# A change to a kernel

A Trainium2 kernel in raw Bass. Each change is traced through the code before it is run; then its result is given, and at the end why.

## The inputs

From the reference program:

~~~python
D_MODEL = 1024
BATCH = 1
SEQ = 256
DEPTH = 1
HEAD_DIM = 64
NSA_HEADS = 8
NSA_KV_HEADS = 2
NSA_GROUP = NSA_HEADS // NSA_KV_HEADS
SB_HEADS = 8
CMP_BLOCK = 32
CMP_STRIDE = 16
CMP_HIDDEN = HEAD_DIM
SEL_BLOCK = 64
SEL_TOPK = 16
WINDOW = 512
NSA_QBLOCK = 64
SB_QBLOCK = 128
N_BUCKETS = 32
MAX_DISTANCE = 128
D_FF = 4 * D_MODEL
EPS = 1e-6
FORCED_BONUS = 1e4
NEG_BLOCK = -1e9
NEG_LOGIT = -1e30
Q_A_W = NSA_HEADS * HEAD_DIM
KV_A_W = NSA_KV_HEADS * HEAD_DIM
GATE_A_W = NSA_HEADS * 3
SB_W = SB_HEADS * HEAD_DIM
IN_SPLITS = (Q_A_W, KV_A_W, KV_A_W, KV_A_W, KV_A_W, KV_A_W, KV_A_W, GATE_A_W, SB_W, SB_W, SB_W, D_MODEL, D_MODEL)
IN_WIDTH = Q_A_W + 6 * KV_A_W + GATE_A_W + 3 * SB_W + 2 * D_MODEL
MEM_LEN = 256
CHUNK = 128
SG_GROUPS = 8
SG_GROUP_DIM = 64
SG_WIDTH = SG_GROUPS * SG_GROUP_DIM
MLA_HEADS = 8
MLA_NOPE = 64
MLA_ROPE = 32
MLA_V = 64
MLA_QK = MLA_NOPE + MLA_ROPE
MLA_Q_RANK = 384
MLA_KV_RANK = 256
MLA_WIDTH = MLA_HEADS * MLA_V
MEM_HEADS = 4
COL_U = 0
def setup_inputs(seed=0):
    out = dict(first_inputs(seed))
    for name, value in second_inputs(seed + 1).items():
        if name != "x":
            out[name + "_2"] = value
    return out
def setup_inputs(seed=0):
    import zlib
    import numpy as np
    out = dict(_drawn_inputs(seed))
    spreads = {}
    factors = {'rel_bias': 3.27,
     'norm1_g': 8.0,
     'norm2_g': 5.325,
     'cmp_k_w1': 3.374,
     'cmp_k_w2': 3.211,
     'q_norm_g': 8.0,
     'k_norm_g': 8.0,
     'ffn1_norm_2': 2.901,
     'mix_norm_2': 2.846,
     'b_gate_2': 21.573,
     'sg_ln_g_2': 39.058,
     'sg_ln_b_2': 64.0,
     'mla_cq_norm_2': 8.0,
     'mla_ckv_norm_2': 8.0,
     'mla_q_norm_2': 8.0,
     'mla_k_norm_2': 8.0,
     'mem_norm_2': 8.0,
     'mem_q_norm_2': 8.0,
     'mem_k_norm_2': 8.0,
     'ffn2_norm_2': 10.623,
     'sg_b_2': 6.536}
    for name, (base, spread) in spreads.items():
        noise = np.random.default_rng([zlib.crc32(name.encode()), seed]).standard_normal(out[name].shape)
        drawn = base * np.exp(spread * noise) if base else spread * noise
        out[name] = __import__('jax').numpy.asarray(drawn.astype(out[name].dtype))
    for name, factor in factors.items():
        out[name] = (out[name] * factor).astype(out[name].dtype)
    return out
~~~

## The kernel

This version passes the check below. Parts that the changes do not touch are left out, as marked.

~~~python
from contextlib import ExitStack
import numpy as np
import concourse.bass as bass
from concourse import mybir
F32 = mybir.dt.float32
F32R = mybir.dt.float32r
I32 = mybir.dt.int32
ACT = mybir.ActivationFunctionType
ALU = mybir.AluOpType
AX = mybir.AxisListType
P = 128
T = 256
TT = T // P
# ... lines 14 to 20 left out
N_CMP = 15
# ... lines 22 to 25 left out
HALVES = 4
# ... lines 27 to 135 left out
def shape_constants():
# ... lines 137 to 150 left out
    m[MAT["spread"]] = ((k == q) | (k == N_CMP + 1)) & (q < N_CMP)
# ... lines 152 to 170 left out
    sees = np.stack([i >= CMP_STRIDE * 2 - 1, i >= 0])
    return m, buckets, {"angle": angle, "phase": phase, "sees_a_block": sees, "eps": np.full((1, P), EPS)}
def plan_psum(proj, attn, long):
    where, used = {}, [0] * 8
    for names, banks in ((proj, [0, 1, 2]), (attn, [3, 4, 5, 6]), (long, [7])):
        for n, name in enumerate(names):
            b = banks[n % len(banks)]
            assert name not in where, name
            where[name] = (b, used[b])
            used[b] += 1
    return where
def proj_names():
    out = ["mem_ss", "mem_k0", "mem_k1", "x_ss", "mem_k2", "mem_k3", "bias"]
    out += ["ada0a", "ada0b", "ada1a", "ada1b", "mem_v0", "mem_v1"]
    out += ["vsw0", "vsw1", "vsb0", "vsb1", "ga", "kc", "vc", "ks", "kw"]
    out += [f"qa{b}" for b in range(4)] + [f"kb{b}" for b in range(4)] + [f"qb{b}" for b in range(4)]
    out += ["ada2a", "ada2b", "cmp_hid_k", "cmp_hid_v", "ada3a", "ada3b", "ma0", "cmp_turn_k", "cmp_turn_v"]
    out += ["ga_turn", "ma1", "cmp_out_k", "cmp_out_v", "ma2", "ma3", "ma4", "ma5", "ada4a", "ada4b", "ma6", "ma7"]
    out += ["mb0", "ada5a", "ada5b"] + [f"mb{b}" for b in range(1, 8)]
    for m in range(KD):
        out += [f"up_nsa{m}", f"up_sb{m}"]
    out += [f"mix{m}" for m in range(KD)]
    out += [f"w1_{m}" for m in range(KF)] + [f"w2_{m}" for m in range(KD)]
    def swiglu(p):
        return [f"{p}{w}{m}" for m in range(KF2) for w in "gu"] + [f"{p}d{m}" for m in range(KD)]
    out += swiglu("f1")
    out += [f"cq{b}" for b in range(3)] + [f"ckv{b}" for b in range(2)] + ["kr"] + [f"qm{b}" for b in range(4)]
    out += ["kr_rot"]
    out += [f"uq{h}" for h in range(8)] + [f"uk{b}" for b in range(4)] + ["uv0", "uv1", "sv0", "sv1"]
    out += [f"su{b}" for b in range(4)]
    out += [f"gate{b}" for b in range(24)]
    for m in range(KD):
        out += [f"br_a{m}", f"br_b{m}", f"br_c{m}"]
    out += [f"mix2_{m}" for m in range(KD)]
    out += swiglu("f2")
    return out
def attn_names():
    out = [f"ss_mem_k{b}" for b in range(4)]
    out += [f"ss_{n}" for n in ("ks", "kw", "qa0", "qa1", "qa2", "qa3")]
# ... lines 210 to 216 stand in the diff
    out += [f"ss_uq{h}" for h in range(8)] + [f"ss_uk{h}" for h in range(8)]
    out += ["mla0"]
    for h in range(8):
        out += [f"mla{h + 1}" if h < 7 else "mem0", f"mlat{h}"]
    for h in range(4):
        out += [f"mem{h + 1}"] * (h < 3) + [f"memt{h}"]
    out += [f"sg{b}{c}" for b in range(4) for c in range(TT)]
    return out
def long_names():
    out = [f"sbo{b}" for b in range(4)] + [f"nsao{b}" for b in range(4)] + ["x1_ss", "x2_ss", "x3_ss"]
    out += [f"mlao{b}" for b in range(4)] + [f"memo{b}" for b in range(4)] + ["x4_ss"]
    return out
ROW_MEM, ROW_X, ROW_1, ROW_2, ROW_3, ROW_4 = range(6)
def build(nc, stream, ada, x_t, mem_t, cols_d, mats_d, buckets_d, table_d, pos_d, cmp_w2_d,
          cmp_pos_d, sg_w_d, sg_b_d, sg_ln_d, out_t):
    n_slots = stream.shape[0]
    where = plan_psum(proj_names(), attn_names(), long_names())
    with ExitStack() as ctx:
        def sb(name, shape, dt=F32):
            return ctx.enter_context(nc.sbuf_tensor(name, shape, dt))
        def sem(name):
            return ctx.enter_context(nc.semaphore(name))
        psum = [ctx.enter_context(nc.psum_tensor(f"bank{b}", [P, 512], F32)) for b in range(8)]
        rounded_view = {}
        def sb_split(name, shape):
            first = -(-nc.sbuf_base // 32) * 32
            t = sb(name, shape)
            rounded_view[t.name] = nc.alloc_sbuf_tensor_at(name + "_rounded", shape, F32R, offset=first)
            return t
        def R(ap):
            return bass.AP(rounded_view[ap.tensor.name], ap.offset, ap.ap)
        def flat(t):
            return t.rearrange("p a b -> p (a b)")
        def flat4(t):
            return t.rearrange("p a b c d -> p (a b c d)")
        ring = sb_split("ring", [P, RING * SLOT * P])
        rounded = sb_split("rounded", [P, HALVES * SLOT * P])
        ada_ring = sb("ada_ring", [P, ADA_RING, D])
        ada_acc = sb_split("ada_acc", [P, 2, D])
# ... lines 256 to 280 left out
        bias_steps = wide[0:8, 8:23, :].rearrange("h a b -> h (a b)").rearrange("h (t c) -> h t c", c=N_CMP)
# ... lines 282 to 287 left out
        mem_v = sb("mem_v", [P, TT, 512])
# ... lines 289 to 291 left out
        vcat = sb("vcat", [P, TT, 2, 2, P])
# ... lines 293 to 295 left out
        pair_v = sb("pair_v", [P, TT, 8, P])
        bias_cmp = sb("bias_cmp", [P, 8, TT, N_CMP])
# ... lines 298 to 301 left out
        gate_tanh = sb("gate_tanh", [P, TT, 24])
# ... lines 303 to 310 left out
        sg_v = flat4(vcat[:, :, :, :, :])[:, 0:1024].rearrange("p (t c) -> p t c", t=TT)
        stats = sb("stats", [P, 2, 4, 6])
        turned = sb("turned", [P, 2, 2, 512])
        turned_c = turned[0:16, :, :, 384:512]
        kc_ext = flat(turned[:, 0, :, :])[:, 0:576].rearrange("p (w t) -> p w t", w=2)
        gate_raw = turned[0:24, 1, 0, 0:T]
        row_squares = turned[:, :, :, :].rearrange("p a b c -> p (a b c)").rearrange("p (k t) -> p k t", t=T)
# ... lines 318 to 324 left out
        sg_stat = sb("sg_stat", [P, TT, 12])
# ... lines 326 to 359 left out
        def evacuated(eng, name):
            b, k = where[name]
            eng.wait_ge(bank_free[b], k + 1)
# ... lines 363 to 382 left out
        def bank(name):
            return psum[where[name][0]]
        def free(ins, name):
            ins.then_inc(bank_free[where[name][0]], 1)
# ... lines 387 to 400 left out
        def _(sp):
# ... lines 402 to 416 left out
            evacuated(sp, "mem_ss")
# ... lines 418 to 428 left out
            for m in range(KD):
                evacuated(sp, f"f2d{m}")
# ... lines 431 to 433 left out
        def _(pe):
# ... lines 435 to 437 left out
            def claim(name):
                b, k = where[name]
                if k:
                    pe.wait_ge(bank_free[b], k)
                return psum[b]
            def done(ins, name):
                ins.then_inc(bank_full[where[name][0]], 1)
                slot_at[name] = max(at["chunk"] - 1, 0) // SLOT
# ... lines 446 to 467 left out
            def project(name, k, rhs, ready=None):
                ps = claim(name)
# ... lines 470 to 478 left out
                done(ins, name)
            def project_first(name, rhs, row):
                ps = claim(name)
# ... lines 482 to 494 left out
                done(ins, name)
            def project_tokens(names, k, lhs, width):
                ps = [claim(n) for n in names]
                hi, lo = lhs
                for i in range(k):
                    chunk = at["chunk"]
                    w_hi, w_lo = take(width // P)
                    for t in range(TT):
# ... lines 503 to 508 left out
                        if i == k - 1:
                            done(ins, names[t])
            def sum_squares(name, matrix, n=1):
                ps = claim("ss_" + name)
# ... lines 513 to 517 left out
                done(ins, "ss_" + name)
            def sum_gathered(name, row):
                ps = claim(name)
# ... lines 521 to 523 left out
                done(mm(ps[:, 0:T], mat("ones"), row_squares[:, KD - 1, :], stop=True), name)
            def sum_row(name, row, src):
                ps = claim(name)
# ... lines 527 to 529 left out
                done(ins, name)
            def ada_part(j):
                pe.wait_ge(ada_summed, j + 1)
                for half in range(2):
                    name = f"ada{j}{'ab'[half]}"
                    ps = claim(name)
# ... lines 536 to 538 left out
                    done(ins, name)
# ... lines 540 to 552 left out
            done(mm(claim("bias")[0:8, 0:512], table[:, :], buckets[:, :], True, True), "bias")
# ... lines 554 to 575 left out
            for w, n in enumerate("kv"):
                evacuated(pe, n + "c" if n == "v" else "kc")
                name = f"cmp_hid_{n}"
                ps = claim(name)
                for j in range(32):
                    chunk = at["chunk"]
                    ins = mm(ps[0:N_CMP + 2, 0:P], kc_ext[:, w, j:j + 257:CMP_STRIDE], take_plain(), j == 0, j == 31)
                    if j < 31:
                        give_back(ins, chunk)
                done(ins, name)
            def cmp_turn():
                for w, n in enumerate("kv"):
                    evacuated(pe, f"cmp_hid_{n}")
                    ps = claim(f"cmp_turn_{n}")
                    done(mm(ps[:, 0:N_CMP], cmp_sb[0:N_CMP + 2, w, :], mats[0:N_CMP + 2, MAT["spread"], 0:N_CMP],
                            True, True), f"cmp_turn_{n}")
                evacuated(pe, "ga")
                ps = claim("ga_turn")
                for t in range(TT):
                    ins = mm(ps[:, t * 24:(t + 1) * 24], gate_raw[:, t * P:(t + 1) * P], mats[0:24, MAT["ident"], 0:24], t == 0, t == TT - 1)
                done(ins, "ga_turn")
            def cmp_out():
                evacuated(pe, "cmp_turn_k")
                ps = claim("cmp_out_k")
                done(mm(ps[:, 0:N_CMP], cmp_w2[:, 0, :], cmp_turned[:, 0, 0:N_CMP], True, True), "cmp_out_k")
                evacuated(pe, "cmp_turn_v")
                ps = claim("cmp_out_v")
                done(mm(ps[0:N_CMP, 0:P], cmp_turned[:, 1, 0:N_CMP], cmp_w2[:, 1, :], True, True), "cmp_out_v")
            def cmp_sum():
                evacuated(pe, "cmp_out_k")
                done(mm(claim("ss_cmp")[:, 0:N_CMP], mat("halves"), cmp_k[:, 1, 0:N_CMP], True, True), "ss_cmp")
            def sb_scores(h):
                evacuated(pe, f"kb{h // 2}")
                evacuated(pe, f"qb{h // 2}")
                ps = claim(f"sbz{h}")
                mm(ps[:, 0:T], pair_k[:, h, 0:P], pair_q[:, h // 2, :], True)
                done(mm(ps[:, T:T + P], pair_k[:, h, P:T], pair_q[:, h // 2, P:T], stop=True), f"sbz{h}")
            def sb_logits(h):
                pe.wait_ge(softplus_ready, h + 1)
                ps = bank(f"sbz{h}")
                soft = sbw[:, h % 2, 2, :]
                mm(ps[:, 0:T], mat("neg_suffix"), soft[:, 0:T])
                mm(ps[:, P:T], mat("neg_ones"), soft[:, T:T + P])
                mm(ps[:, T:T + P], mat("neg_suffix"), soft[:, T:T + P])
                mm(ps[:, 0:P], mat("ident"), mat("not_before"))
                mm(ps[:, T:T + P], mat("ident"), mat("not_before"), stop=True).then_inc(sb_logits_ready, 1)
            def sb_values(h):
                evacuated(pe, f"sbz{h}")
                name = f"sbo{h // 2}"
                ps = claim(name) if h % 2 == 0 else bank(name)
                w = sbw[:, h % 2, 3, :]
                mm(ps[:, 0:T], pair_v[:, 0, h, :], w[:, 0:T], h % 2 == 0)
                ins = mm(ps[:, P:T], pair_v[:, 1, h, :], w[:, T:T + P], stop=h % 2 == 1)
                if h % 2 == 1:
                    done(ins, name)
            ada_part(3)
            def nsa_scores(i):
                b, s = i // 2, i % 2
                for c, q, k in (("a", slice(0, P), slice(0, 272)), ("b", slice(P, T), slice(0, 272)),
                                ("c", slice(P, T), slice(272, 528))):
                    ps = claim(f"nsa{i}{c}")
                    done(mm(ps[:, 0:k.stop - k.start], qa[:, b, q], kcat[:, s, k], True, True), f"nsa{i}{c}")
            def turn_block(ps, at_col, src):
                return nc.tensor.transpose(ps[:, at_col:at_col + P], src, mat("ident"))
            def nsa_turn(i):
                pe.wait_ge(weights_ready, i + 1)
                w = logit[:, 1 - i % 2, :]
                for br, c in enumerate("sw"):
                    ps = claim(f"nsat{i}{c}")
# ... lines 645 to 654 stand in the diff
                ps = claim(name) if s == 0 else bank(name)
                for br, c in enumerate("sw"):
                    evacuated(pe, f"nsat{i}{c}")
# ... lines 658 to 664 stand in the diff
            evacuated(pe, "vsb0")
            evacuated(pe, "vsb1")
            sb_scores(0)
            for h in range(8):
                project(f"ma{h}", KD, u_parts)
                if h == 0:
                    cmp_turn()
                if h == 1:
                    cmp_out()
                if h == 2:
                    cmp_sum()
                if h == 5:
                    ada_part(4)
                if h < 7:
                    sb_scores(h + 1)
                sb_logits(h)
                if h == 7:
                    for n in ("vsw0", "vsw1", "ks", "kw", "qa0", "qa1", "qa2", "qa3", "cmp_out_v"):
                        evacuated(pe, n)
                    pe.wait_ge(cmp_k_ready, 1)
                    nsa_scores(0)
                if h:
                    sb_values(h - 1)
            sb_values(7)
            nsa_scores(1)
            for i in range(8):
                project(f"mb{i}", KD, u_parts)
                if i == 0:
                    ada_part(5)
                if i:
                    nsa_values(i - 1)
                nsa_turn(i)
                if i < 6:
                    nsa_scores(i + 2)
            nsa_values(7)
            for m in range(KD):
                project(f"up_nsa{m}", 4, (attn_a, attn_a_lo1), (lambda i: evacuated(pe, f"nsao{i}")) if m == 0 else None)
                project(f"up_sb{m}", 4, (attn_b, attn_b_lo1), (lambda i: evacuated(pe, f"sbo{i}")) if m == 0 else None)
            for m in range(KD):
                project(f"mix{m}", KD, (merged, merged_lo1), (lambda i: pe.wait_ge(merged_ready, i + 1)) if m == 0 else None)
# ... lines 705 to 736 left out
            evacuated(pe, "kr")
            done(mm(claim("kr_rot")[:, 0:T], mat("rotate"), kr[:, 0, :], True, True), "kr_rot")
# ... lines 739 to 744 left out
            def sum_k_squares(b):
                for h in (2 * b, 2 * b + 1):
                    pe.wait_ge(k_squares_ready, h + 1)
                    done(mm(claim(f"ss_uk{h}")[:, 0:T], mat("ones"), k_squares[:, 2 * (h % 2) + b % 2, :], True, True),
# ... lines 749 to 761 left out
            def scores(i):
                if i < 8:
                    ps = claim(f"mla{i}")
                    mm(ps[:, 0:P], pair_q[:, i, 0:P], pair_k[:, i, 0:P], True)
                    done(mm(ps[:, P:384], pair_q[:, i, P:T], pair_k[:, i, :], stop=True), f"mla{i}")
                else:
                    h = i - 8
                    evacuated(pe, f"qm{h}")
                    evacuated(pe, f"mem_k{h}")
                    ps = claim(f"mem{h}")
                    mm(ps[:, 0:T], qa[:, h, 0:P], mem_k[:, h, :], True)
                    done(mm(ps[:, T:2 * T], qa[:, h, P:T], mem_k[:, h, :], stop=True), f"mem{h}")
            def turn(i):
                pe.wait_ge(weights_ready, 8 + i + 1)
                w = logit[:, 1 - i % 2, :]
                if i < 8:
                    ps = claim(f"mlat{i}")
                    for j in range(3):
                        ins = turn_block(ps, j * P, w[:, j * P:(j + 1) * P])
                    done(ins, f"mlat{i}")
                else:
                    ps = claim(f"memt{i - 8}")
                    for kt in range(2):
                        for qt in range(2):
                            j = qt * 2 + kt
                            ins = turn_block(ps, (kt * 2 + qt) * P, w[:, j * P:(j + 1) * P])
                    done(ins, f"memt{i - 8}")
            def values(i):
                w = turned[:, i % 2, 0, :]
                if i < 8:
                    evacuated(pe, f"mlat{i}")
                    name = f"mlao{i // 2}"
                    ps = claim(name) if i % 2 == 0 else bank(name)
                    mm(ps[:, 0:T], pair_v[:, 0, i, :], w[:, 0:T], i % 2 == 0)
                    ins = mm(ps[:, P:T], pair_v[:, 1, i, :], w[:, T:T + P], stop=i % 2 == 1)
                    if i % 2:
                        done(ins, name)
                else:
                    h = i - 8
                    evacuated(pe, f"memt{h}")
                    ps = claim(f"memo{h}")
                    mm(ps[:, 0:T], mem_v[:, 0, h * P:(h + 1) * P], w[:, 0:T], True)
                    done(mm(ps[:, 0:T], mem_v[:, 1, h * P:(h + 1) * P], w[:, T:2 * T], stop=True), f"memo{h}")
            for n in ("uv0", "uv1", "mem_v0", "mem_v1"):
                evacuated(pe, n)
# ... lines 807 to 818 left out
            pe.wait_ge(sg_ln_ready, TT)
            pe.wait_ge(sg_w_ready, 1)
            for b in range(4):
                for c in range(TT):
                    name = f"sg{b}{c}"
                    ps = claim(name)
                    mm(ps[:, 0:T], sg_v[:, c, b * P:(b + 1) * P], sg_w[:, 2 * b:2 * b + 2, :], True)
                    done(mm(ps[:, 0:T], mats[0:1, MAT["ones"], :], sg_b[:, b * T:(b + 1) * T], stop=True), name)
            values(11)
            pe.wait_ge(sg_ready, 4)
            for m in range(KD):
                project(f"br_a{m}", 4, (attn_a, attn_a_lo2))
                project(f"br_b{m}", 4, (attn_b, attn_b_lo2), (lambda i: evacuated(pe, f"mlao{i}")) if m == 0 else None)
                project(f"br_c{m}", 4, (attn_c, attn_c_lo2), (lambda i: evacuated(pe, f"memo{i}")) if m == 0 else None)
# ... lines 833 to 837 left out
        def _(pool):
# ... lines 839 to 867 left out
            evacuated(pool, "bias")
            pool.memset(vcmp, 0.0).then_inc(zeros_ready, 1)
            for c in range(N_CMP):
# ... lines 871 to 876 left out
            for h in range(8):
# ... lines 878 to 883 left out
                for t in range(TT):
                    pool.dma_start(bias_cmp[:, h, t, :],
                                   bass.AP(step.tensor, step.offset + (T - 1 - t * P) * N_CMP,
                                           [[step.ap[0][0], 1], [-N_CMP, P], [1, N_CMP]])).then_inc(loaded["bias"], 16)
# ... lines 888 to 920 left out
        def _(act):
# ... lines 922 to 930 left out
            def output(name, reach=HALVES):
                ahead(name, reach)
                full(act, name)
            def taken(name):
                ahead(name)
                evacuated(act, name)
            def square(name):
                n = n_squares[0]
                n_squares[0] += 1
                output(name)
                a(squares[:, n % SQ, :], bank(name)[:, 0:T], ACT.Square).then_inc(squares_ready, 1)
            def inv_rms(name, width, last_reader):
                n = n_rinv[0]
                n_rinv[0] += 1
                output("ss_" + name)
                free(a(log_ms[:, :], bank("ss_" + name)[:, 0:T], ACT.Ln, scale=1.0 / width, bias=col("eps")), "ss_" + name)
# ... lines 947 to 956 left out
            def row_inv(name, reach=HALVES):
                n_row[0] += 1
                output(name, reach)
                free(a(log_ms[:, :], bank(name)[:, 0:T], ACT.Ln, scale=1.0 / D, bias=col("eps")), name)
                evacuated(act, name)
# ... lines 962 to 974 left out
            def copy(dst, name, src=None, **kw):
                output(name)
                free(a(dst, bank(name)[:, 0:T] if src is None else src, ACT.Copy, **kw), name)
            def spread_heads(dst, name):
                output(name)
# ... lines 980 to 982 left out
                free(a(dst[:, :, 1, HD:P], src[:, :, 1, :], ACT.Copy), name)
# ... lines 984 to 1005 left out
            for t in range(TT):
                copy(mem_v[:, t, :], f"mem_v{t}", bank(f"mem_v{t}")[:, :])
            act.wait_ge(zeros_ready, 4)
            for t in range(TT):
                output(f"vsw{t}")
                src = bank(f"vsw{t}")[:, 0:256].rearrange("p (r s d) -> p r s d", r=2, d=HD)
                a(vcat[:, t, :, 0, 0:HD], src[:, :, 0, :], ACT.Copy)
                free(a(vcat[:, t, :, 1, HD:P], src[:, :, 1, :], ACT.Copy), f"vsw{t}")
            for t in range(TT):
                spread_heads(pair_v[:, t, :, :], f"vsb{t}")
            copy(gate_raw, "ga", bank("ga")[0:24, 0:T])
            for w, n in enumerate(("kc", "vc")):
                copy(kc_ext[:, w, 0:T], n)
# ... lines 1019 to 1025 left out
            for b in range(4):
                output(f"kb{b}")
                ps = bank(f"kb{b}")
                a(pair_k[LO, 2 * b, :], ps[LO, 0:T], ACT.Copy)
                free(a(pair_k[HI, 2 * b + 1, :], ps[HI, 0:T], ACT.Copy), f"kb{b}")
            for b in range(4):
                copy(pair_q[:, b, :], f"qb{b}", scale=HD ** -0.5)
            for w, n in enumerate("kv"):
                copy(cmp_sb[0:N_CMP + 2, w, :], f"cmp_hid_{n}", bank(f"cmp_hid_{n}")[0:N_CMP + 2, 0:P])
            def sb_log(h):
                output(f"sbz{h}")
# ... lines 1037 to 1040 left out
            def sb_exp(h):
                act.wait_ge(sb_logits_ready, h + 1)
                free(a(sbw[:, h % 2, 3, :], bank(f"sbz{h}")[:, 0:384], ACT.Exp), f"sbz{h}")
            sb_log(0)
            act.wait_ge(loaded["bias"], 16 * 24)
            for h in range(8):
                copy(gates[:, h, :], f"ma{h}")
                if h == 0:
                    nc.scalar.preload_act_table_set("exp_and_others")
                    for w, n in enumerate("kv"):
                        output(f"cmp_turn_{n}")
                        a(cmp_tanh[:, w, 0:N_CMP], bank(f"cmp_turn_{n}")[:, 0:N_CMP], ACT.Tanh, scale=0.5).then_inc(cmp_tanh_ready, 1)
                    output("ga_turn")
                    free(a(gate_tanh[:, :, :], bank("ga_turn")[:, 0:48].rearrange("p (t g) -> p t g", t=TT), ACT.Tanh, scale=0.5), "ga_turn")
                    nc.scalar.preload_act_table_set("natural_log_exp_and_others")
                if h == 1:
                    output("cmp_out_k")
                    a(cmp_k[:, 0, 0:N_CMP], bank("cmp_out_k")[:, 0:N_CMP], ACT.Copy)
                    free(a(cmp_k[:, 1, 0:N_CMP], bank("cmp_out_k")[:, 0:N_CMP], ACT.Square), "cmp_out_k")
                    output("cmp_out_v")
                    ps = bank("cmp_out_v")
                    act.wait_ge(zeros_ready, 5)
                    a(vcmp[0:N_CMP, 0, 0:HD], ps[0:N_CMP, 0:HD], ACT.Copy)
                    free(a(vcmp[0:N_CMP, 1, HD:P], ps[0:N_CMP, HD:P], ACT.Copy), "cmp_out_v")
                if h == 2:
                    output("ss_cmp")
                    free(a(cmp_k[:, 2, 0:N_CMP], bank("ss_cmp")[:, 0:N_CMP], ACT.Ln, scale=1.0 / HD, bias=col("eps")), "ss_cmp")
                    taken("ss_cmp")
                    a(cmp_k[:, 3, 0:N_CMP], cmp_k[:, 2, 0:N_CMP], ACT.Exp, scale=-0.5).then_inc(cmp_rinv_ready, 1)
                if h < 7:
                    sb_log(h + 1)
                sb_exp(h)
            def exps(i, parts):
                ahead(f"nsa{i}c" if i < 8 else f"mla{i - 8}")
                act.wait_ge(logits_ready, i + 1)
                for k, (src, dst) in parts.items():
                    ins = a(dst, src, ACT.Exp, bias=stats[:, i % 2, 0, k:k + 1], accum_out=stats[:, i % 2, 1, k:k + 1])
                ins.then_inc(weights_raw, 1)
            def nsa_exp(i):
                w = logit[:, 1 - i % 2, :]
                at = [w[:, 0:128], w[:, 128:256], w[:, 256:512], w[:, 512:768], w[:, 768:768 + N_CMP], w[:, 784:784 + N_CMP]]
                exps(i, {k: (s, s) for k, s in enumerate(at)})
            nsa_exp(0)
            nc.scalar.preload_act_table_set("exp_and_others")
            for i in range(8):
                output(f"mb{i}")
                free(a(gates[:, 8 + i, :], bank(f"mb{i}")[:, 0:T], ACT.Tanh, scale=0.5), f"mb{i}")
                if i % 2 == 0:
                    k = i
                    taken(f"ma{k + 1}")
# ... lines 1091 to 1099 stand in the diff
                    act.wait_ge(merged_raw, before + m + 1)
                    a(R(merged[:, m, :]), lo[:, m, :], ACT.Copy).then_inc(merged_rounded, 1)
            def round_hidden(i):
                a(R(hidden[:, i, :]), hidden_lo[:, i, :], ACT.Copy).then_inc(hidden_rounded, 1)
            round_merged(0, merged_lo1)
            nc.scalar.preload_act_table_set("natural_log_exp_and_others")
            row_square(row_squares, x, lambda i: taken(f"mix{i}"))
            row_inv("x1_ss")
            shift_row(ROW_1, 3)
            nc.scalar.preload_act_table_set("silu_and_others")
            for m in range(KF):
                output(f"w1_{m}")
                if m >= 2:
                    act.wait_ge(hidden_raw, m - 1)
                free(a(part[:, m % 2, :], bank(f"w1_{m}")[:, 0:T], ACT.Relu), f"w1_{m}")
                if m:
                    act.wait_ge(hidden_raw, m)
                    round_hidden(m - 1)
            act.wait_ge(hidden_raw, KF)
            round_hidden(KF - 1)
            def square_and_round(row, last, i):
                taken(f"{last}{i}")
                a(row_squares[:, i, :], x[:, i, :], ACT.Square).then_inc(row_squares_ready, 1)
                act.wait_ge(u_normed, row * KD + i + 1)
                a(R(u[:, i, :]), u_lo[:, i, :], ACT.Copy).then_inc(u_rounded, 1)
            for i in range(KD):
                if i == 2:
                    act.wait_ge(rope_angle_ready, 1)
                    a(rope[:, :, :], rope[:, :, :], ACT.Sin).then_inc(rope_ready, 1)
                if i == 4:
                    nc.scalar.preload_act_table_set("natural_log_exp_and_others")
                square_and_round(ROW_2, "w2_", i)
            row_inv("x2_ss")
            nc.scalar.preload_act_table_set("silu_and_others")
            def swiglu(p, before):
                for m in range(KF2):
                    taken(f"{p}g{m}")
                    a(part[:, m % 2, :], part[:, m % 2, :], ACT.Silu).then_inc(silu_ready, 1)
                    if m:
# ... lines 1139 to 1148 left out
            def latent_block(i, name, gain, k):
                square(name)
                free(a(latent[:, i, :], bank(name)[:, 0:T], ACT.Copy, scale=col(gain, k)), name)
# ... lines 1152 to 1156 left out
            output("kr")
# ... lines 1158 to 1161 left out
            free(a(kr[:, 0, :], ps[:, 0:T], ACT.Copy, scale=col("mla_k_rope")), "kr")
# ... lines 1163 to 1175 left out
            def k_square(b):
                output(f"uk{b}")
# ... lines 1178 to 1187 left out
            for t in range(TT):
                spread_heads(pair_v[:, t, :, :], f"uv{t}")
            nc.scalar.preload_act_table_set("gelu_and_others")
            for t in range(TT):
                output(f"sv{t}")
                free(a(sg_v[:, t, :], bank(f"sv{t}")[:, :], ACT.Gelu), f"sv{t}")
            for b in range(4):
                output(f"su{b}")
                free(a(attn_a[:, b, :], bank(f"su{b}")[:, 0:T], ACT.Gelu), f"su{b}")
# ... lines 1197 to 1201 left out
            def attend(i):
# ... lines 1203 to 1205 left out
                else:
# ... lines 1207 to 1214 left out
                    free(a(stats[:, i % 2, 3, 5:6], stats[:, i % 2, 1, 1:2], ACT.Copy), f"mem{i - 8}")
            act.wait_ge(half_bias_ready, 1)
            def two_gates(first):
                for g in (first, first + 1):
                    output(f"gate{g}")
                    free(a(gates[:, g, :], bank(f"gate{g}")[:, 0:T], ACT.Tanh, scale=0.5, bias=half_bias[:, g:g + 1]), f"gate{g}")
            attend(0)
            two_gates(0)
            for i in range(12):
# ... lines 1224 to 1227 left out
                if i < 8:
                    copy(turned[:, i % 2, 0, 0:384], f"mlat{i}", bank(f"mlat{i}")[:, 0:384])
                else:
                    copy(turned[:, i % 2, 0, :], f"memt{i - 8}", bank(f"memt{i - 8}")[:, :])
# ... lines 1232 to 1241 left out
        def _(dve):
# ... lines 1243 to 1252 left out
            def output(name):
                ahead(name)
                full(dve, name)
            def taken(name):
                ahead(name)
                evacuated(dve, name)
            def split_output(hi, lo, name):
                output(name)
                step(v.tensor_copy(R(hi), bank(name)[:, 0:T]))
                free(v.tensor_tensor(R(lo), bank(name)[:, 0:T], R(hi), ALU.subtract), name)
# ... lines 1263 to 1267 left out
            def normalise(name, outs, gain, rows=(slice(0, P),)):
# ... lines 1269 to 1273 left out
                free(ins, name)
# ... lines 1275 to 1291 left out
            def ada_step():
# ... lines 1293 to 1304 left out
                if k == 0:
                    if j >= 2:
                        output(f"ada{j - 2}b")
# ... lines 1308 to 1314 left out
            def ada_reduce(j):
                at = mod[:, j * 8:(j + 1) * 8]
                for half in range(2):
                    name = f"ada{j}{'ab'[half]}"
                    output(name)
                    free(v.tensor_reduce(out=at[:, half * 4:half * 4 + 4], in_=bank(name)[:, :].rearrange("p (k i) -> p k i", i=P),
# ... lines 1321 to 1343 left out
            for b in range(4):
# ... lines 1345 to 1347 left out
                if b == 2:
                    output("bias")
                    free(v.tensor_copy(bias_line, bank("bias")[0:8, :]), "bias")
# ... lines 1351 to 1356 left out
            for n, off in (("ks", 0), ("kw", P)):
                ahead("ss_" + n)
                r = take_rinv()
                late = 272 + off
                for s, rr in enumerate((LO, HI)):
                    for first, dst in ((0, off), (P, late)):
# ... lines 1363 to 1365 left out
                free(ins, n)
# ... lines 1367 to 1383 left out
            def softplus(h):
                ahead(f"sbz{h}")
                dve.wait_ge(sb_log_ready, h + 1)
                w = sbw[:, h % 2, :, :]
                step(v.scalar_tensor_tensor(out=w[:, 2, :], in0=bank(f"sbz{h}")[:, 0:384], scalar=0.0, in1=w[:, 1, :],
                                            op0=ALU.max, op1=ALU.add))
                v.tensor_tensor(w[:, 2, 0:P], w[:, 2, 0:P], before, ALU.mult)
                v.tensor_tensor(w[:, 2, T:T + P], w[:, 2, T:T + P], before, ALU.mult).then_inc(softplus_ready, 1)
            softplus(0)
            for h in range(8):
                if h == 0:
                    for w, n in enumerate("kv"):
                        ahead(f"cmp_turn_{n}")
                        dve.wait_ge(cmp_tanh_ready, w + 1)
                        th = cmp_tanh[:, w, 0:N_CMP]
                        step(v.tensor_scalar(th, th, 0.5, 0.5, ALU.mult, ALU.add))
                        free(v.tensor_tensor(cmp_turned[:, w, 0:N_CMP], th, bank(f"cmp_turn_{n}")[:, 0:N_CMP], ALU.mult), f"cmp_turn_{n}")
                    taken("ga_turn")
                    step(v.tensor_scalar(gate_tanh[:, :, :], gate_tanh[:, :, :], 0.5, 0.5, ALU.mult, ALU.add))
                    for t in range(TT):
                        g = gate_tanh[:, t, :].rearrange("p (h r) -> p h r", r=3)
                        v.tensor_copy(gate_t[:, :, 2 * t:2 * t + 2], g[:, :, 1:3])
                        v.tensor_scalar(gate_t[:, :, 4 + t], g[:, :, 0], col("sees_a_block", t), None, ALU.mult).then_inc(gate_t_ready, 1)
                if h == 2:
                    ahead("ss_cmp")
                    dve.wait_ge(cmp_rinv_ready, 1)
                    for s, rr in enumerate((LO, HI)):
                        ins = v.scalar_tensor_tensor(out=kcat[rr, s, T:T + N_CMP], in0=cmp_k[rr, 0, 0:N_CMP],
                                                     scalar=col("k_cmp_norm", 0, rr), in1=cmp_k[rr, 3, 0:N_CMP],
                                                     op0=ALU.mult, op1=ALU.mult)
                    ins.then_inc(cmp_k_ready, 1)
                if h < 7:
                    softplus(h + 1)
                for _ in range(2 if h < 6 else 1):
                    ada_step()
                if h and h % 2 == 0:
                    split_output(attn_b[:, h // 2 - 1, :], attn_b_lo1[:, h // 2 - 1, :], f"sbo{h // 2 - 1}")
                if h == 5:
                    ada_reduce(4)
            def nsa_logits(i):
# ... lines 1424 to 1430 stand in the diff
                    return v.scalar_tensor_tensor(out=out, in0=ps, scalar=HD ** -0.5, in1=b, op0=ALU.mult, op1=ALU.add)
                def both(b):
                    return b.unsqueeze(1).to_broadcast([P, 2, P])
                for c, t, dst, b in (("a", 0, early, bias[:, h, P:T]), ("b", 1, late[:, :, 0:P], bias[:, h, 0:P])):
                    output(f"nsa{i}{c}")
                    ps = bank(f"nsa{i}{c}")
                    add(dst, ps[:, 0:256].rearrange("p (r k) -> p r k", r=2), both(b))
                    free(add(w[:, 768 + 16 * t:768 + 16 * t + N_CMP], ps[:, T:T + N_CMP], bias_cmp[:, h, t, :]), f"nsa{i}{c}")
                output(f"nsa{i}c")
                free(add(late[:, :, P:T], bank(f"nsa{i}c")[:, 0:256].rearrange("p (r k) -> p r k", r=2), both(bias[:, h, P:T])), f"nsa{i}c")
                for c in "abc":
                    taken(f"nsa{i}{c}")
                v.tensor_reduce(out=st[:, 0, 0:2], in_=early, axis=AX.X, op=ALU.max, negate=True)
                v.tensor_reduce(out=st[:, 0, 4:6], in_=w[:, 768:800].rearrange("p (t k) -> p t k", t=2)[:, :, 0:N_CMP],
                                axis=AX.X, op=ALU.max, negate=True)
                v.tensor_reduce(out=st[:, 0, 2:4], in_=late, axis=AX.X, op=ALU.max, negate=True).then_inc(logits_ready, 1)
            def scale_weights(i, n, parts, gate=None):
                dve.wait_ge(weights_raw, i + 1)
                st = stats[:, i % 2, :, :]
                step(v.tensor_scalar(st[:, 2, 0:n], st[:, 1, 0:n], 1e-30, None, ALU.max))
                step(v.reciprocal(st[:, 3 if gate is None else 2, 0:n], st[:, 2, 0:n]))
                if gate is not None:
                    step(v.tensor_tensor(st[:, 3, 0:n], st[:, 2, 0:n], gate, ALU.mult))
                for k, p in enumerate(parts):
                    ins = v.tensor_scalar(p, p, st[:, 3, k:k + 1], None, ALU.mult)
                ins.then_inc(weights_ready, 1)
            def nsa_scale(i):
                w = logit[:, 1 - i % 2, :]
                scale_weights(i, 6, [w[:, 0:128], w[:, 128:256], w[:, 256:512], w[:, 512:768], w[:, 768:768 + N_CMP],
                                     w[:, 784:784 + N_CMP]], gate_t[:, i // 2 + 4 * (i % 2), :])
            dve.wait_ge(loaded["bias"], 16 * 24)
            nsa_logits(0)
            split_output(attn_b[:, 3, :], attn_b_lo1[:, 3, :], "sbo3")
            nsa_logits(1)
            dve.wait_ge(gate_t_ready, TT)
            nsa_scale(0)
# ... lines 1467 to 1479 stand in the diff
                v.tensor_tensor(R(lo[:, m, :]), lo[:, m, :], R(merged[:, m, :]), ALU.subtract).then_inc(merged_ready, 1)
            def rest_of_hidden(n, i):
                dve.wait_ge(hidden_rounded, n + 1)
                v.tensor_tensor(R(hidden_lo[:, i, :]), hidden_lo[:, i, :], R(hidden[:, i, :]), ALU.subtract).then_inc(hidden_ready, 1)
            for m in range(KD):
                dve.wait_ge(tanh_ready, m // 2 + 1)
                taken(f"mb{m}")
                for n, g, dst in ((f"up_nsa{m}", m, merged_lo1[:, m, :]), (f"up_sb{m}", 8 + m, part[:, m % 2, :])):
                    output(n)
                    free(v.scalar_tensor_tensor(out=dst, in0=gates[:, g, :], scalar=1.0, in1=bank(n)[:, 0:T],
                                                op0=ALU.add, op1=ALU.mult), n)
                taken(f"up_nsa{m}")
                taken(f"up_sb{m}")
                v.tensor_tensor(merged_lo1[:, m, :], merged_lo1[:, m, :], part[:, m % 2, :], ALU.add).then_inc(merged_raw, 1)
                if m:
                    rest_of_merged(m - 1, m - 1, merged_lo1)
                dve.wait_ge(merged_raw, m + 1)
            rest_of_merged(KD - 1, KD - 1, merged_lo1)
            def add_residual(name, m, gate):
                output(name)
                free(v.scalar_tensor_tensor(out=x[:, m, :], in0=bank(name)[:, 0:T], scalar=gate, in1=x[:, m, :],
                                            op0=ALU.mult, op1=ALU.add), name)
            dve.wait_ge(mod_ready, 6)
            for m in range(KD):
                add_residual(f"mix{m}", m, mod[:, 16 + m:17 + m])
            for i in range(KD):
                taken(f"mix{i}")
            norm_row(u, u_lo, x, mod[:, 32:40], ROW_1, mod[:, 24:32])
            def rope_steps():
                dve.wait_ge(loaded["pos"], 16)
                step(v.tensor_copy(pos[:, :], pos_i[:, :]))
                yield
                for r in range(4):
                    step(v.tensor_scalar(rope[:, r, :], pos[:, :], col("angle", r), None, ALU.mult))
                    yield
                step(v.tensor_scalar(rope_n, rope[:, :, :], 1.0 / TWO_PI, BIG, ALU.mult, ALU.add))
                yield
                step(v.tensor_scalar(rope_n, rope_n, -BIG, None, ALU.add))
                yield
# ... lines 1519 to 1547 left out
            def swiglu(p, row, before):
                dve.wait_ge(row_rinv_ready, row + 1)
                for m in range(KF2):
                    output(f"{p}g{m}")
                    if m >= 2:
                        dve.wait_ge(hidden_raw, before + m - 1)
                    free(v.tensor_tensor(part[:, m % 2, :], bank(f"{p}g{m}")[:, 0:T], row_rinv[:, :], ALU.mult), f"{p}g{m}")
                    output(f"{p}u{m}")
                    free(v.tensor_tensor(hidden_lo[:, m, :], bank(f"{p}u{m}")[:, 0:T], row_rinv[:, :], ALU.mult), f"{p}u{m}")
# ... lines 1557 to 1581 left out
            output("kr_rot")
            taken("kr")
            step(v.tensor_tensor(kr[:, 1, :], kr[:, 0, :], rope[:, ROPE_C, :], ALU.mult))
            free(v.tensor_tensor(part[:, 0, :], bank("kr_rot")[:, 0:T], rope[:, ROPE_S, :], ALU.mult), "kr_rot")
# ... lines 1586 to 1588 left out
            def mla_q_gain(h):
# ... lines 1590 to 1593 left out
                free(v.scalar_tensor_tensor(out=part[:, h % 2, :], in0=bank(f"uq{h}")[:, 0:T],
# ... lines 1595 to 1606 left out
            for h in range(8):
# ... lines 1608 to 1612 left out
                if h % 2:
                    free(ins, name)
                v.tensor_tensor(pair_k[pe_rows, h, :], kr[pe_rows, 1, :], r[pe_rows, :], ALU.mult).then_inc(normed, 1)
            for t in range(TT):
# ... lines 1617 to 1620 left out
            def sg_norm():
# ... lines 1622 to 1624 left out
                for t in range(TT):
# ... lines 1626 to 1629 left out
            def logits(i):
                w, st = logit[:, 1 - i % 2, :], stats[:, i % 2, :, :]
                if i >= 2:
                    output(f"mlat{i - 2}" if i < 10 else f"memt{i - 10}")
                if i < 8:
                    name = f"mla{i}"
                    output(name)
# ... lines 1637 to 1640 left out
                    free(v.scalar_tensor_tensor(out=w[:, T:384], in0=ps[:, T:384], scalar=scale, in1=mat("not_after"),
# ... lines 1642 to 1645 left out
                else:
                    name = f"mem{i - 8}"
                    output(name)
# ... lines 1649 to 1668 left out
            for b in range(4):
                taken(f"su{b}")
                for c in range(TT):
                    name = f"sg{b}{c}"
                    output(name)
# ... lines 1674 to 1676 left out
                    free(ins, name)
# ... lines 1678 to 1681 left out
            for m in range(KD):
                for k, c in enumerate("abc"):
                    taken(f"gate{8 * k + m}")
                    n = f"br_{c}{m}"
                    output(n)
                    dst = merged_lo2[:, m, :] if k == 0 else part[:, k - 1, :]
                    free(v.scalar_tensor_tensor(out=dst, in0=gates[:, 8 * k + m, :], scalar=1.0, in1=bank(n)[:, 0:T],
# ... lines 1689 to 1758 left out
~~~

## The check

Each version is built for the chip and then run in the instruction-level simulator with its race detector on. The run must end, and the outputs must be finite and agree with the reference within bounds. A version can fail by a data race, a semaphore race, a deadlock, NaN or inf, wrong values, a read of memory that it has not written, or a refusal by the build. The simulator fills memory that was never written with NaN and refuses most reads of bytes that still belong to an earlier tile.

## Change 1, to the kernel above

~~~diff
--- before.py
+++ after.py
@@ -210,7 +210,7 @@
     out += ["sbz0", "sbz1", "sbz2", "ss_cmp"] + [f"sbz{h}" for h in range(3, 8)]
     out += [f"nsa{i}{c}" for i in (0, 1) for c in "abc"]
     for i in range(8):
-        out += [f"nsat{i}{c}" for c in "swc"]
+        out += [f"nsat{i}{c}" for c in "sw"]
         if i < 6:
             out += [f"nsa{i + 2}{c}" for c in "abc"]
     out += ["ss_cq", "ss_ckv"] + [f"ss_qm{b}" for b in range(4)]
@@ -645,10 +645,9 @@
                     late = T + br * T
                     turn_block(ps, 0, w[:, br * P:(br + 1) * P])
                     turn_block(ps, P, w[:, late:late + P])
-                    done(turn_block(ps, T, w[:, late + P:late + T]), f"nsat{i}{c}")
-                ps = claim(f"nsat{i}c")
-                turn_block(ps[0:N_CMP], 0, w[:, 768:768 + N_CMP])
-                done(turn_block(ps[0:N_CMP], P, w[:, 784:784 + N_CMP]), f"nsat{i}c")
+                    turn_block(ps, T, w[:, late + P:late + T])
+                    cmp = 768 + br * 16
+                    done(turn_block(ps[0:N_CMP], 384, w[:, cmp:cmp + N_CMP]), f"nsat{i}{c}")
             def nsa_values(i):
                 b, s = i // 2, i % 2
                 name = f"nsao{b}"
@@ -658,7 +657,6 @@
                     w = turned[:, i % 2, br, :]
                     mm(ps[:, 0:T], vcat[:, 0, br, s, :], w[:, 0:T], s == 0 and br == 0)
                     mm(ps[:, P:T], vcat[:, 1, br, s, :], w[:, T:T + P])
-                evacuated(pe, f"nsat{i}c")
                 ins = mm(ps[:, 0:T], vcmp[0:N_CMP, s, :], turned_c[0:N_CMP, i % 2, :, :], stop=s == 1)
                 if s == 1:
                     done(ins, name)
@@ -1091,9 +1089,7 @@
                     a(gates[:, k:k + 2, :], gates[:, k:k + 2, :], ACT.Tanh, scale=0.5).then_inc(tanh_ready, 1)
                 if i < 7:
                     nsa_exp(i + 1)
-                copy(turned[:, i % 2, 0, 0:384], f"nsat{i}s", bank(f"nsat{i}s")[:, 0:384])
-                copy(turned_c[0:N_CMP, i % 2, :, :], f"nsat{i}c",
-                     bank(f"nsat{i}c")[0:N_CMP, 0:T].rearrange("p (t q) -> p t q", t=TT))
+                copy(turned[:, i % 2, 0, :], f"nsat{i}s", bank(f"nsat{i}s")[:, :])
             def round_merged(before, lo):
                 for m in range(KD):
                     ahead(f"{'up_sb' if before == 0 else 'br_c'}{m}")
@@ -1424,7 +1420,7 @@
                 h = i // 2 + 4 * (i % 2)
                 w, st = logit[:, 1 - i % 2, :], stats[:, i % 2, :, :]
                 if i >= 2:
-                    output(f"nsat{i - 2}c")
+                    output(f"nsat{i - 2}w")
                 early = w[:, 0:256].rearrange("p (r k) -> p r k", r=2)
                 late = w[:, 256:768].rearrange("p (r k) -> p r k", r=2)
                 def add(out, ps, b):
@@ -1467,13 +1463,13 @@
             ada_reduce(5)
             for i in range(8):
                 output(f"nsat{i}w")
-                free(v.tensor_copy(turned[:, i % 2, 1, 0:384], bank(f"nsat{i}w")[:, 0:384]), f"nsat{i}w")
+                free(v.tensor_copy(turned[:, i % 2, 1, :], bank(f"nsat{i}w")[:, :]), f"nsat{i}w")
+                if i < 7:
+                    nsa_scale(i + 1)
+                if i < 6:
+                    nsa_logits(i + 2)
                 if i and i % 2 == 0:
                     split_output(attn_a[:, i // 2 - 1, :], attn_a_lo1[:, i // 2 - 1, :], f"nsao{i // 2 - 1}")
-                if i < 6:
-                    nsa_logits(i + 2)
-                if i < 7:
-                    nsa_scale(i + 1)
             split_output(attn_a[:, 3, :], attn_a_lo1[:, 3, :], "nsao3")
             def rest_of_merged(n, m, lo):
                 dve.wait_ge(merged_rounded, n + 1)
~~~

### Trace

1. Hunks in order.
 - `attn_names`: each of the eight `nsat` groups loses its `c` name, so all later attention names move up in the order over banks 3 to 6 and get a new bank, a new count in `bank_free` and `bank_full`, or both.
 - `nsa_turn`: the compressed-branch transpose of `w[:, 768 + 16*br ...]` goes to columns 384:512, partitions 0:15, of the `s` or `w` bank.
 - `nsa_values`: the wait on `nsat{i}c` goes.
 - ACT: two copies become one of `bank(...)[:, :]` into `turned[:, i % 2, 0, :]`.
 - DVE `nsa_logits`: the guard is now `nsat{i-2}w`.
 - DVE loop: the `w` copy widens to 512 columns, and the order becomes scale, logits, split.

2. Bank plan. `ss_mem_k` and the six `ss_` names take indices 0 to 9. The `sbz` line takes 10 to 18, `nsa0a..c` take 19 to 21 and `nsa1a..c` take 22 to 24. With the bank as 3 + index mod 4, `nsat0s` is 25 (bank 4), `nsat0w` 26 (bank 5), `nsa2a` 27 (bank 6), `nsa2b` 28 (bank 3), `nsa2c` 29 (bank 4), `nsat1s` 30 (bank 5), `nsat1w` 31 (bank 6). PE claims turn `s`, turn `w`, then scores a, b, c, which is the list order. Trips 6 and 7 have no scores: `nsat6s` is 55, `nsat6w` 56, `nsat7s` 57, `nsat7w` 58. Names and claims agree.

3. Can a claim wait for ever? Each name needs the one four places earlier freed. `nsat0s` needs `nsa0c`, freed by `nsa_logits(0)`. `nsat0w` needs `nsa1a`, freed by `nsa_logits(1)`. `nsa2c` needs `nsat0s`, freed by the ACT copy after `nsa_exp(1)`, which needs only `logits_ready` 2. `nsat1s` needs `nsat0w`, freed by the DVE copy. `nsat1w` needs `nsa2a`, freed by `nsa_logits(2)` in DVE trip 0, and its scores were issued in PE trip 0. The pattern repeats with period five. At the end, `nsat7s` needs `nsa7b` and `nsat7w` needs `nsa7c`, both freed by `nsa_logits(7)` in DVE trip 5. No cycle appears.

4. Does the new DVE order block? In trip 0, `nsa_scale(1)` waits `weights_raw` 2. ACT raises it in `nsa_exp(1)`, which needs `logits_ready` 2 from `nsa_logits(1)` before the loop. In trip 2, `nsa_scale(3)` waits for `nsa_exp(3)`, whose logits came in DVE trip 1. `nsa_logits(4)` then needs `nsa4a..c`; PE issues those at the end of its trip 2, after `nsat2s` is freed by ACT. None of these depends on the delayed split.

5. The moved split frees bank 7 later. `nsao1` is claimed in `nsa_values(2)`, PE trip 3, and needs `nsao0` freed in DVE trip 2. Step 4 shows that DVE trip 2 completes its earlier work from PE trip 2 alone, so the claim is met. `nsao0` itself was filled by `nsa_values(1)` in PE trip 2, before `nsat2w`.

6. Logit reuse. `nsa_logits(2)` overwrites `logit[:, 1, :]`, which turn 0 reads. The guard `output("nsat0w")` waits for the increment on the last transpose of the `w` group. The Trainium skill's tensor engine page says matmuls complete in program order, so that increment also covers the `s` transposes and both compressed ones. `stats` slot 0 was consumed by `nsa_scale(0)` before the loop, and in trip 1 `nsa_scale(2)` uses slot 0 while `nsa_logits(3)` uses slot 1. The guard is enough.

7. Value mapping. `br` 0 moves `768:783` to `turned[0:15, i % 2, 0, 384:512]`, and `br` 1 moves `784:799` to index 1. Those are query tiles 0 and 1, matching `turned_c[0:N_CMP, i % 2, :, :]` streamed into `ps[:, 0:T]`. The matmul follows both `evacuated(pe, f"nsat{i}{c}")` waits, so its operand is complete. Reuse of the slot by copy `i + 2` follows `nsa_values(i)` in PE order.

8. Bank contents under the wide copies. Which instruction writes columns 384:512 on partitions 15 to 127? The three 128-wide transposes cover columns 0:384. The fourth is `turn_block(ps[0:N_CMP], 384, ...)`, so its output names 15 partitions. The copies read `bank(f"nsat{i}s")[:, :]` and `bank(f"nsat{i}w")[:, :]`, all 128 partitions and 512 columns. In that column range, 113 partitions come from no transpose of the group.

9. Could an earlier tenant of bank 4 have filled them? Its names up to `nsat0s` are indices 1, 5, 9, 13, 17 and 21: `ss_mem_k1`, `ss_kw`, `ss_qa3`, `ss_cmp`, `sbz6`, `nsa0c`. The printed reads of the sums are `0:T`. `ss_cmp` writes `0:N_CMP`, `sbz6` writes columns 0:384, and `nsa0c` writes 0:256. The widest `nsa` write anywhere is 272 columns. Bank 5, used by `nsat0w`, has the same kinds of tenant. The body of `sum_squares` is left out, as are most of the ACT and DVE preambles, so an initial fill cannot be ruled out; none is printed. `memt`, which does fill 512 columns on 128 partitions, comes much later.

10. Does a transpose's clearing of flags help? The PSUM page of the Trainium skill says that clearing touches `has_written` bits and not data. The corner keeps its never-written state. The replaced code read only `[:, 0:384]` and `[0:N_CMP, 0:T]`, which stayed inside written bytes.

11. Would the values reach an output? Only `turned_c[0:N_CMP]` of those columns is multiplied, and `row_squares` is rewritten by `row_square` before `x1_ss` reads it. The arithmetic result would therefore be right. The failure is the read itself, first by the ACT copy of `nsat0s` or the DVE copy of `nsat0w`.

12. Forecast: banks, counts, guards and order hold. The fault that stands, met on every schedule in trip 0, is the full-bank copy of a region whose partitions 15 to 127 in columns 384:512 nothing printed has written. A read of unwritten PSUM is the expected first failure. An unseen initial fill is the chief route to a pass.

Verdict before the run: it reads memory that it has not written, or goes out of bounds (chance of passing: 14 in 100).

### Result

The version read memory that it had not written, or went out of bounds.

~~~text
RuntimeError: Attempt to read data for psum tensor bank5 (id: 6) accessed memory that's partially uninitialized
~~~

## Trying a fix

Step 8 of the trace found this fault. The message's bank5 holds `nsat0w`, whose DVE copy in trip 0 reads the unwritten 113 partitions of columns 384:512. The ACT copy of `nsat0s` has the same slip, so both copies are split along the written bytes.

~~~diff
--- before.py
+++ after.py
@@ -1090,5 +1090,7 @@
                 if i < 7:
                     nsa_exp(i + 1)
-                copy(turned[:, i % 2, 0, :], f"nsat{i}s", bank(f"nsat{i}s")[:, :])
+                output(f"nsat{i}s")
+                a(turned[:, i % 2, 0, 0:384], bank(f"nsat{i}s")[:, 0:384], ACT.Copy)
+                free(a(turned[0:N_CMP, i % 2, 0, 384:512], bank(f"nsat{i}s")[0:N_CMP, 384:512], ACT.Copy), f"nsat{i}s")
             def round_merged(before, lo):
                 for m in range(KD):
@@ -1464,5 +1466,6 @@
             for i in range(8):
                 output(f"nsat{i}w")
-                free(v.tensor_copy(turned[:, i % 2, 1, :], bank(f"nsat{i}w")[:, :]), f"nsat{i}w")
+                v.tensor_copy(turned[:, i % 2, 1, 0:384], bank(f"nsat{i}w")[:, 0:384])
+                free(v.tensor_copy(turned[0:N_CMP, i % 2, 1, 384:512], bank(f"nsat{i}w")[0:N_CMP, 384:512]), f"nsat{i}w")
                 if i < 7:
                     nsa_scale(i + 1)
~~~

Each copy now reads only what the four transposes of its group wrote. `free` stays on the second copy, so `bank_free` still rises once per name, and the `vsw` copies already rely on a last copy covering the one before it. The two copies of a pair touch disjoint bytes. The remaining risk is a fault in the new DVE order or the narrower guard that the stopped run never reached; steps 4 and 6 make that unlikely. Chance of passing: 88 in 100.

The patched version passed the check.

The run confirms that reads kept to the written bytes close the fault, and that the new DVE order and the narrower guard pass in the simulator; the patched version was not run on a chip. The patch cures the fault at both copies. It gives up the single wide copy: each group now takes two, four a trip where the kernel before the change had three. Neither hunk was tested alone.

## Why change 1 failed

The deciding rule, that a copy out of PSUM must read only written bytes, is in the check and the message. The Trainium skill's PSUM page adds that `first_mm` clears bits, not data, so it fills nothing. Before the change, the copies read `[:, 0:384]` and `[0:N_CMP, 0:T]`, inside written bytes. By the printed code a chip would copy stale bytes that no printed matmul uses; this was not run on a chip.

The trace in hindsight. The forecast was right, and by the real cause. Step 8 decided it, with the bank history of step 9 and the clearing rule of step 10. The result settles the doubt of step 9 for bank 5: no hidden fill covered the region. Of the two candidates in step 11, the DVE copy of `nsat0w` is the one that stopped the run, since `nsat1s`, next in that bank, cannot be claimed before that copy frees it. Step 11's claim about harmless values rests partly on the left-out body of `row_square`. The order, count and guard arguments of steps 2 to 6 were not tested by the failure; the patched version keeps those lines and passes.

To carry over. When a change packs a small transpose into a shared PSUM bank and widens the copy out of it, compare the copy's partitions and columns with the union of what every writer of that bank has written, corner by corner.
